# A change to a kernel

A Trainium2 kernel in Tile for eight cores. Each change is traced through the code before it is run; then its result is given, and at the end why.

## The reference

~~~python
import math
import jax, jax.numpy as jnp
from jax import lax
import numpy as np
D_MODEL = 1024
BATCH = 1
SEQ = 512
DEPTH = 1
CONV_C = 1024
CONV_W = 31
FOX_HEADS = 16
FOX_HD = 64
FOX_W = FOX_HEADS * FOX_HD
Q_BLOCK = 128
IN_SPLITS = (CONV_C, CONV_C, FOX_W, FOX_W, FOX_W, FOX_HEADS, D_MODEL, D_MODEL)
IN_COLS = sum(IN_SPLITS)
PEER_HEADS = 8
PEER_NKEYS = 128
PEER_EXPERTS = PEER_NKEYS * PEER_NKEYS
PEER_DK = 256
PEER_TOPK = 16
PEER_CHUNK = 128
EPS = 1e-6
NEG = -1e30
kernel_name = "hybrid_conv_fox_peer_block"
def rmsnorm(x, g):
    xf = x.astype(jnp.float32)
    y = xf * lax.rsqrt(jnp.mean(xf * xf, axis=-1, keepdims=True) + EPS)
    return (y * g.astype(jnp.float32)).astype(x.dtype)
def layernorm(x, g, b):
    xf = x.astype(jnp.float32)
    mu = jnp.mean(xf, axis=-1, keepdims=True)
    var = jnp.mean(jnp.square(xf - mu), axis=-1, keepdims=True)
    y = (xf - mu) * lax.rsqrt(var + EPS)
    return (y * g.astype(jnp.float32) + b.astype(jnp.float32)).astype(x.dtype)
def conformer_conv(z_val, z_gate, conv_w, conv_b, ln_g, ln_b, w_conv_out):
    z = z_val * jax.nn.sigmoid(z_gate)
    z = lax.conv_general_dilated(
        z, conv_w[:, None, :].astype(z.dtype), window_strides=(1,),
        padding=[(CONV_W - 1, 0)], dimension_numbers=("NWC", "WIO", "NWC"),
        feature_group_count=CONV_C) + conv_b
    z = layernorm(z, ln_g, ln_b)
    z = z * jax.nn.sigmoid(z)
    return z @ w_conv_out
def forgetting_attention(q, k, v, c):
    B, H, S, hd = q.shape
    nb = S // Q_BLOCK
    scale = 1.0 / math.sqrt(hd)
    qb = q.reshape(B, H, nb, Q_BLOCK, hd).transpose(2, 0, 1, 3, 4)
    cb = c.reshape(B, H, nb, Q_BLOCK).transpose(2, 0, 1, 3)
    kf = k.astype(jnp.float32)
    vf = v.astype(jnp.float32)
    kpos = jnp.arange(S)
    def one_block(args):
        qi, ci, i = args
        s = jnp.einsum("bhqd,bhkd->bhqk", qi.astype(jnp.float32), kf) * scale
        s = s + ci[..., :, None] - c[:, :, None, :]
        qpos = i * Q_BLOCK + jnp.arange(Q_BLOCK)
        mask = kpos[None, :] <= qpos[:, None]
        p = jax.nn.softmax(jnp.where(mask, s, NEG), axis=-1)
        return jnp.einsum("bhqk,bhkd->bhqd", p, vf)
    out = lax.map(one_block, (qb, cb, jnp.arange(nb)))
    return out.transpose(1, 2, 0, 3, 4).reshape(B, H, S, hd).astype(q.dtype)
def peer_ffn(h, peer_wq, peer_k1, peer_k2, peer_u, peer_v):
    B, S, D = h.shape
    T = B * S
    ht = h.reshape(T, D)
    q = (ht @ peer_wq).reshape(T, PEER_HEADS, PEER_DK).astype(jnp.float32)
    half = PEER_DK // 2
    s1 = jnp.einsum("thd,hnd->thn", q[..., :half], peer_k1.astype(jnp.float32))
    s2 = jnp.einsum("thd,hnd->thn", q[..., half:], peer_k2.astype(jnp.float32))
    v1, i1 = lax.top_k(s1, PEER_TOPK)
    v2, i2 = lax.top_k(s2, PEER_TOPK)
    cand = (v1[..., :, None] + v2[..., None, :]).reshape(T, PEER_HEADS, PEER_TOPK * PEER_TOPK)
    sc, pos = lax.top_k(cand, PEER_TOPK)
    e1 = jnp.take_along_axis(i1, pos // PEER_TOPK, axis=-1)
    e2 = jnp.take_along_axis(i2, pos % PEER_TOPK, axis=-1)
    experts = (e1 * PEER_NKEYS + e2).reshape(T, PEER_HEADS * PEER_TOPK)
    gates = jax.nn.softmax(sc, axis=-1).reshape(T, PEER_HEADS * PEER_TOPK)
    nc = T // PEER_CHUNK
    def chunk(args):
        hc, ec, gc = args
        u = peer_u[ec]
        a = jax.nn.gelu(jnp.einsum("ckd,cd->ck", u, hc).astype(jnp.float32)) * gc
        vv = peer_v[ec]
        return jnp.einsum("ck,ckd->cd", a.astype(vv.dtype), vv)
    out = lax.map(chunk, (ht.reshape(nc, PEER_CHUNK, D),
                          experts.reshape(nc, PEER_CHUNK, -1),
                          gates.reshape(nc, PEER_CHUNK, -1)))
    return out.reshape(B, S, D).astype(h.dtype)
def setup_float32(seed: int = 0) -> dict:
    key = jax.random.key(0)
    ks = jax.random.split(key, 20)
    f32 = jnp.float32
    D = D_MODEL
    nrm = lambda k, shape, s: jax.random.normal(k, shape, f32) * s
    return {
        "x": nrm(ks[0], (BATCH, SEQ, D), 1.0),
        "norm1_g": 1.0 + nrm(ks[1], (D,), 0.02),
        "w_in": nrm(ks[2], (D, IN_COLS), D ** -0.5),
        "conv_w": nrm(ks[3], (CONV_W, CONV_C), CONV_W ** -0.5),
        "conv_b": nrm(ks[4], (CONV_C,), 0.02),
        "conv_ln_g": 1.0 + nrm(ks[5], (CONV_C,), 0.02),
        "conv_ln_b": nrm(ks[6], (CONV_C,), 0.02),
        "w_conv_out": nrm(ks[7], (CONV_C, D), CONV_C ** -0.5),
        "fox_bf": 1.0 + 4.0 * jax.random.uniform(ks[8], (FOX_HEADS,), f32),
        "w_fox_out": nrm(ks[9], (FOX_W, D), FOX_W ** -0.5),
        "w_out": nrm(ks[10], (D, D), D ** -0.5),
        "norm2_g": 1.0 + nrm(ks[11], (D,), 0.02),
        "peer_wq": nrm(ks[12], (D, PEER_HEADS * PEER_DK), D ** -0.5),
        "peer_k1": nrm(ks[13], (PEER_HEADS, PEER_NKEYS, PEER_DK // 2), (PEER_DK // 2) ** -0.5),
        "peer_k2": nrm(ks[14], (PEER_HEADS, PEER_NKEYS, PEER_DK // 2), (PEER_DK // 2) ** -0.5),
        "peer_u": nrm(ks[15], (PEER_EXPERTS, D), D ** -0.5),
        "peer_v": nrm(ks[16], (PEER_EXPERTS, D), PEER_HEADS ** -0.5),
        "normf_g": 1.0 + nrm(ks[17], (D,), 0.02),
    }
def reference_float32(x, norm1_g, w_in, conv_w, conv_b, conv_ln_g, conv_ln_b, w_conv_out,
              fox_bf, w_fox_out, w_out, norm2_g, peer_wq, peer_k1, peer_k2,
              peer_u, peer_v, normf_g):
    B, S, D = x.shape
    idx = np.cumsum(IN_SPLITS)[:-1].tolist()
    for _ in range(DEPTH):
        h = rmsnorm(x, norm1_g)
        z = h @ w_in
        a_val, a_gate, q, k, v, f_logit, g_a, g_b = jnp.split(z, idx, axis=-1)
        ya = conformer_conv(a_val, a_gate, conv_w, conv_b, conv_ln_g, conv_ln_b, w_conv_out)
        heads = lambda t: t.reshape(B, S, FOX_HEADS, FOX_HD).transpose(0, 2, 1, 3)
        log_f = jax.nn.log_sigmoid(f_logit.astype(jnp.float32) + fox_bf.astype(jnp.float32))
        c = jnp.cumsum(log_f, axis=1).transpose(0, 2, 1)
        ob = forgetting_attention(heads(q), heads(k), heads(v), c)
        yb = ob.transpose(0, 2, 1, 3).reshape(B, S, FOX_W) @ w_fox_out
        mix = (jax.nn.sigmoid(g_a) * ya + jax.nn.sigmoid(g_b) * yb) @ w_out
        x = x + mix
        x = x + peer_ffn(rmsnorm(x, norm2_g), peer_wq, peer_k1, peer_k2, peer_u, peer_v)
    return rmsnorm(x, normf_g)
_drawn_inputs = setup_float32
def setup_float32(seed=0):
    import zlib
    import numpy as np
    out = dict(_drawn_inputs(seed))
    spreads = {}
    factors = {'norm1_g': 2.818,
     'conv_ln_g': 11.544,
     'conv_ln_b': 12.207,
     'normf_g': 8.245,
     'conv_b': 5.343,
     'norm2_g': 4.913}
    for name, (base, spread) in spreads.items():
        noise = np.random.default_rng([zlib.crc32(name.encode()), seed]).standard_normal(out[name].shape)
        drawn = base * np.exp(spread * noise) if base else spread * noise
        out[name] = __import__('jax').numpy.asarray(drawn.astype(out[name].dtype))
    for name, factor in factors.items():
        out[name] = (out[name] * factor).astype(out[name].dtype)
    return out
def setup_inputs():
    return {k: jnp.asarray(v).astype(jnp.bfloat16) for k, v in setup_float32(0).items()}
def reference(**inputs):
    out = reference_float32(**{k: v.astype(jnp.float32) for k, v in inputs.items()})
    return jax.tree.map(lambda v: v.astype(jnp.bfloat16), out)
~~~

## The kernel

This version passes the check below.

~~~python
from contextlib import ExitStack
import concourse.bass as bass
import concourse.tile as tile
from concourse import mybir
ALL = ("core_a", "core_b", "hbm")
BF = mybir.dt.bfloat16
F32 = mybir.dt.float32
U32 = mybir.dt.uint32
AF = mybir.ActivationFunctionType
OP = mybir.AluOpType
AX = mybir.AxisListType
def input_shard_spec():
    return {
        "conv_w": (None, ALL),
        "conv_b": (ALL,),
        "fox_bf": (ALL,),
        "peer_wq": (None, ALL),
        "peer_k1": (ALL, None, None),
        "peer_k2": (ALL, None, None),
        "peer_u": (ALL, None),
        "peer_v": (ALL, None),
    }
def bc(ap, shape):
    return ap.to_broadcast(shape)
def kernel(tc, ins, outs):
    nc = tc.nc
    with nc.allow_low_precision(reason="bf16 matmul operands"), ExitStack() as es:
        E = mybir.EngineType
        es.enter_context(tc.manual_schedule(engines={E.PE, E.Activation, E.DVE, E.SP}))
        _body(tc, nc, ins, outs[0], es)
def _body(tc, nc, ins, out, es):
    D, T, P = 1024, 512, 128
    EPS = 1e-6
    x = ins["x"].rearrange("b s d -> (b s) d")
    w_in = ins["w_in"]
    group = [list(range(8))]
    keep = es.enter_context(tc.sbuf_pool(name="keep", bufs=1))
    snd_g = keep.tile([P, 8, 2, 64], BF, name="snd_g")
    rcv_g = keep.tile([P, 8, 2, 64], BF, name="rcv_g")
    snd_c = keep.tile([P, 8, 64], BF, name="snd_c")
    rcv_c = keep.tile([P, 8, 64], BF, name="rcv_c")
    snd_o = keep.tile([P, 8, 64], BF, name="snd_o")
    rcv_o = keep.tile([P, 8, 64], BF, name="rcv_o")
    h2T = [keep.tile([P, 4, 64], BF, name=f"h2T{h}") for h in range(2)]
    h2all = [keep.tile([P, 8, 4, 64], BF, name=f"h2all{h}") for h in range(2)]
    scr = keep.tile([1, 8, 8], BF, name="scr")
    col = es.enter_context(ExitStack())
    ctx = {}
    ctx["cc"] = col.enter_context(tc.collective(
        replica_groups=group, shared_outs=[rcv_c[:], rcv_g[:], rcv_o[:], h2all[0][:], h2all[1][:]], sems=5))
    sem = list(ctx["cc"].sems)
    def send(k, dst, src, **pat):
        inc = ctx["cc"].remote_dma_broadcast_einops(dst[:], src, remote_sem=sem[k], **pat)
        return lambda: ctx["cc"].wait_inc(sem[k], inc, acquire=[dst[:]])
    late = es.enter_context(tc.sbuf_pool(name="late", bufs=1, side="right"))
    prestk = es.enter_context(ExitStack())
    pre = prestk.enter_context(tc.sbuf_pool(name="pre", bufs=1, side="right"))
    mid = es.enter_context(ExitStack())
    mp = mid.enter_context(tc.sbuf_pool(name="mid", bufs=1))
    early = es.enter_context(ExitStack())
    ep = early.enter_context(tc.sbuf_pool(name="early", bufs=1, side="right"))
    nc.scalar.preload_act_table_set("natural_log_exp_and_others")
    xt = [ep.tile([P, D], BF, name=f"xt{i}") for i in range(4)]
    for i in range(4):
        nc.sync.dma_start(out=xt[i][:], in_=x[i * P:(i + 1) * P, :])
    ident = keep.tile([P, P], BF, name="ident")
    nc.gpsimd.memset(ident[:], 0.0)
    nc.gpsimd.affine_select(out=ident[:], in_=ident[:], pattern=[[-1, P]], compare_op=OP.not_equal,
                            fill=1.0, base=0, channel_multiplier=1)
    g1row = keep.tile([8, P], BF, name="g1row")
    nc.scalar.dma_start(out=g1row[:], in_=ins["norm1_g"].rearrange("(k p) -> k p", p=P))
    def wcol(t, off, n):
        nc.sync.dma_start(out=t, in_=w_in[:, bass.ds(pid * n + off, n)].rearrange("(k p) c -> p k c", p=P))
    pid = nc.sync.partition_id()
    wt = {}
    def wproj(nm, off):
        wt[nm] = ep.tile([P, 8, P], BF, name="w_" + nm)
        wcol(wt[nm][:], off, P)
    wproj("q", 2048)
    w_v = ep.tile([P, 8, 130], BF, name="w_v")
    wcol(w_v[:, :, 128:130], 5120, 2)
    wcol(w_v[:, :, 0:128], 4096, P)
    wproj("k", 3072)
    wproj("ag", 1024)
    wproj("av", 0)
    wproj("ga", 5136)
    wproj("gb", 6160)
    x_own = keep.tile([64, D], BF, name="x_own")
    nc.sync.dma_start(out=x_own[:], in_=x[bass.ds(pid * 64, 64), :])
    wco = mp.tile([P, 8, D], BF, name="wco")
    wfo = mp.tile([P, 8, D], BF, name="wfo")
    wo = mp.tile([P, 8, D], BF, name="wo")
    def big(t, nm, k0=0, k1=8):
        for k in range(k0, k1):
            nc.sync.dma_start(out=t[:, k, :], in_=ins[nm][k * P:(k + 1) * P, :])
    big(wfo, "w_fox_out")
    big(wco, "w_conv_out")
    wq = keep.tile([P, 8, 256], BF, name="wq")
    kn = keep.tile([P, 2, P], BF, name="kn")
    gf = keep.tile([P, P], BF, name="gf")
    DEPS = D * EPS
    deps = keep.tile([P, 1], F32, name="deps")
    nc.vector.memset(deps[:], DEPS)
    cwrow = keep.tile([32, P], BF, name="cwrow")
    nc.gpsimd.dma_start(out=cwrow[0:31, :], in_=ins["conv_w"][:, :])
    nc.gpsimd.dma_start(out=cwrow[31:32, :], in_=ins["conv_b"][:].unsqueeze(0))
    bfb = keep.tile([P, 2], BF, name="bfb")
    nc.gpsimd.dma_start(out=bfb[:], in_=ins["fox_bf"][:].unsqueeze(0).to_broadcast([P, 2]))
    crow = keep.tile([24, P], BF, name="crow")
    for i, nm in enumerate(["norm2_g", "conv_ln_g", "conv_ln_b"]):
        nc.gpsimd.dma_start(out=crow[i * 8:i * 8 + 8, :], in_=ins[nm].rearrange("(k p) -> k p", p=P))
    warm = keep.tile([P, 512], BF, name="warm")
    nc.vector.memset(warm[:], 0.0)
    ones = keep.tile([P, P], BF, name="ones")
    nc.vector.memset(ones[:], 1.0)
    tri = keep.tile([P, 2, P], BF, name="tri")
    nc.gpsimd.memset(tri[:], -1.0)
    nc.gpsimd.affine_select(out=tri[:, 0, :], in_=tri[:, 0, :], pattern=[[1, P]], compare_op=OP.is_ge,
                            fill=0.0, base=0, channel_multiplier=-1)
    cmask = keep.tile([P, P], BF, name="cmask")
    nc.gpsimd.memset(cmask[:], 0.0)
    nc.gpsimd.affine_select(out=cmask[:], in_=cmask[:], pattern=[[-1, P]], compare_op=OP.is_ge,
                            fill=-1e30, base=0, channel_multiplier=1)
    iou = keep.tile([P, P], U32, name="iou")
    nc.gpsimd.iota(iou[:], pattern=[[1, P]], base=0, channel_multiplier=0)
    iota2 = keep.tile([P, P, 2], BF, name="iota2")
    nc.gpsimd.tensor_copy(iota2[:], bc(iou[:].unsqueeze(2), [P, P, 2]))
    M7, M14 = 0xFFFFFF80, 0xFFFFC000
    cst = keep.tile([P, 2], U32, name="cst")
    nc.vector.memset(cst[:, 0:1], M7)
    nc.vector.memset(cst[:, 1:2], M14)
    c3 = ep.tile([P, 4, 38], BF, name="c3")
    nc.gpsimd.memset(c3[:], 0.0)
    selb = keep.tile([38, 2, P], BF, name="selb")
    sela = keep.tile([38, 2], BF, name="sela")
    for o in (0, 32):
        r = slice(o, o + 6)
        nc.vector.tensor_add(sela[r], ident[r, o:o + 2], ident[r, o + 2:o + 4])
        nc.vector.tensor_add(sela[r], sela[r], ident[r, o + 4:o + 6])
        nc.vector.tensor_copy(selb[r], bc(sela[r].unsqueeze(2), [6, 2, P]))
    ps = es.enter_context(tc.psum_pool(name="ps", bufs=1))
    def acc(shape=(P, 512), dt=F32, tag="acc", bufs=4):
        return ps.tile(list(shape), dt, tag=tag, bufs=bufs, name="ps_" + tag)
    def trp(shape, dt=BF):
        return ps.tile(list(shape), dt, tag="tr", bufs=2, name="ps_tr")
    pw = acc()
    for _ in range(4):
        nc.tensor.matmul(pw[:], warm[:, 0:P], warm[:], start=True, stop=True)
    g1s = keep.tile([P, 8], F32, name="g1s")
    g1p = trp([P, 8])
    nc.tensor.transpose(g1p[:], g1row[:], ident[0:8, 0:8])
    nc.vector.tensor_scalar(g1s[:], g1p[:], 32.0, None, OP.mult)
    hT = ep.tile([P, 8, T], BF, name="hT")
    for i in range(4):
        pxa, pxb = trp([P, 5, P]), acc((P, 3, P), BF)
        for k in range(8):
            nc.tensor.transpose(pxa[:, k, :] if k < 5 else pxb[:, k - 5, :], xt[i][:, k * P:(k + 1) * P], ident[:])
        if i < 2:
            for _ in range(2):
                nc.tensor.matmul(pw[:], warm[:, 0:P], warm[:], start=True, stop=True)
        ts = slice(i * P, (i + 1) * P)
        nc.vector.tensor_tensor(hT[:, 0:5, ts], pxa[:], bc(g1s[:, 0:5].unsqueeze(2), [P, 5, P]), OP.mult)
        for k in range(5, 8):
            nc.scalar.activation(hT[:, k, ts], pxb[:, k - 5, :], AF.Copy, scale=g1s[:, k:k + 1])
    rt = ep.tile([P, 4], F32, name="rt")
    for i in range(4):
        sq = ep.tile([P, D], BF, name="sqx", tag="tmp2", bufs=2)
        if i % 2 == 0:
            nc.vector.scalar_tensor_tensor(sq[:], xt[i][:], 1.0, xt[i][:], OP.mult, OP.mult, accum_out=rt[:, i:i + 1])
        else:
            nc.scalar.activation(sq[:], xt[i][:], AF.Square, accum_out=rt[:, i:i + 1])
    nc.scalar.activation(rt[:], rt[:], AF.Ln, bias=deps[:])
    nc.scalar.activation(rt[:], rt[:], AF.Exp, scale=-0.5)
    def proj(w, p_=None, c=slice(0, T), ks=(0, 8)):
        p_ = p_ or acc()
        for k in range(*ks):
            nc.tensor.matmul(p_[:, c], w[:, k, :], hT[:, k, c], start=(k == 0), stop=(k == 7))
        return p_
    qT = ep.tile([P, T], BF, name="qT")
    kT = ep.tile([P, T], BF, name="kT")
    pq = proj(wt["q"])
    vv = ep.tile([P, 4, P], BF, name="vv")
    fz = ep.tile([P, 4, 2], F32, name="fz")
    pvs = []
    for b in range(2):
        pv = acc((P, 2, 130))
        for i in range(2):
            for k in range(8):
                nc.tensor.matmul(pv[:, i, :], hT[:, k, (2 * b + i) * P:(2 * b + i + 1) * P], w_v[:, k, :],
                                 start=(k == 0), stop=(k == 7))
        pvs.append(pv)
    cps = trp([P, 32])
    nc.tensor.transpose(cps[:], cwrow[:], ident[0:32, 0:32])
    for t in range(4):
        nc.vector.scalar_tensor_tensor(fz[:, t, :], pvs[t // 2][:, t % 2, 128:130], rt[:, t:t + 1], bfb[:], OP.mult, OP.add)
    fn = ep.tile([P, 4, 2], F32, name="fn")
    nc.vector.scalar_tensor_tensor(fn[:], fz[:], -1.0, fz[:], OP.mult, OP.min)
    rh = ep.tile([P, 2, 4], F32, name="rh")
    rhb = ep.tile([P, 4], BF, name="rhb")
    nc.vector.tensor_copy(rhb[:], rt[:])
    nc.vector.tensor_tensor(rh[:, 1], rt[:], rhb[:], OP.subtract)
    dgr = ep.tile([P, 2, 4, P], BF, name="dgr")
    for i in range(4):
        nc.vector.tensor_scalar(dgr[:, 0, i], ident[:], rt[:, i:i + 1], None, OP.mult)
        nc.gpsimd.tensor_scalar(dgr[:, 1, i], ident[:], rh[:, 1, i:i + 1], 1.0, OP.mult, OP.mult)
    cw = keep.tile([P, 31], F32, name="cw")
    nc.vector.tensor_scalar(cw[:], cps[:, 0:31], 0.5, None, OP.mult)
    cb = keep.tile([P, 1], F32, name="cb")
    nc.vector.tensor_copy(cb[:], cps[:, 31:32])
    NV, NA = 5, 5
    NP = NV + NA
    dg = ep.tile([P, 31 - NP, P], BF, name="dg")
    for k in range(31 - NP):
        nc.gpsimd.tensor_scalar(dg[:, k, :], ident[:], cw[:, NP + k:NP + k + 1], 1.0, OP.mult, OP.mult)
    def vcopy(t):
        nc.scalar.activation(vv[:, t, :], pvs[t // 2][:, t % 2, 0:128], AF.Copy, scale=rt[:, t:t + 1])
    vcopy(0)
    nc.scalar.activation(fn[:], fn[:], AF.Exp)
    nc.scalar.activation(fn[:], fn[:], AF.Ln, bias=1.0)
    vcopy(1)
    vcopy(2)
    vcopy(3)
    nc.scalar.preload_act_table_set("exp_and_others")
    fl = ep.tile([P, 4, 2], F32, name="fl")
    nc.vector.scalar_tensor_tensor(fl[:], fz[:], 0.0, fn[:], OP.min, OP.subtract)
    def split3(dst, src):
        nc.vector.tensor_copy(dst[:, :, 0, :], src[:])
        nc.vector.tensor_tensor(src[:], src[:], dst[:, :, 0, :], OP.subtract)
        nc.vector.tensor_copy(dst[:, :, 1, :], src[:])
        nc.vector.tensor_tensor(dst[:, :, 2, :], src[:], dst[:, :, 1, :], OP.subtract)
    l3 = ep.tile([P, 4, 3, 2], BF, name="l3")
    split3(l3, fl)
    pk = proj(wt["k"])
    prb = ps.tile([P, T], F32, tag="po", bufs=1, name="ps_o")
    for a in range(2):
        nc.tensor.matmul(prb[:], ones[:], dgr[:, a].rearrange("p i q -> p (i q)"), start=(a == 0), stop=(a == 1))
    rb = ep.tile([P, T], F32, name="rb")
    nc.scalar.copy(rb[:], prb[:])
    pcum = acc((P, 4, 6), tag="sm", bufs=1)
    for i in range(4):
        for a in range(i + 1):
            nc.tensor.matmul(pcum[:, i, :], tri[:, 0 if a == i else 1, :], l3[:, a].rearrange("p s h -> p (s h)"),
                             start=(a == 0), stop=(a == i))
    cs = ep.tile([P, 4, 2], F32, name="cs")
    nc.vector.reduce_sum(cs[:], pcum[:].rearrange("p i (s h) -> p i h s", h=2), AX.X)
    split3(c3[:, :, 0:6].rearrange("p i (s h) -> p i s h", h=2), cs)
    nc.vector.tensor_copy(c3[:, :, 32:38], c3[:, :, 0:6])
    nc.vector.scalar_tensor_tensor(qT[:], pq[:], 0.125, rb[:], OP.mult, OP.mult)
    nc.vector.tensor_tensor(kT[:], pk[:], rb[:], OP.mult)
    pag = proj(wt["ag"], trp([P, T], F32), ks=(0, 4))
    pn = trp([38, T])
    for i in range(4):
        nc.tensor.transpose(pn[:, i * P:(i + 1) * P], c3[:, i], ident[:])
    ncp = ep.tile([38, T], BF, name="ncp")
    nc.scalar.copy(ncp[:], pn[:])
    proj(wt["ag"], pag, ks=(4, 8))
    g2s = keep.tile([P, 8], F32, name="g2s")
    lgs = keep.tile([P, 8], F32, name="lgs")
    lbs = keep.tile([P, 8], F32, name="lbs")
    zc = ep.tile([P, T + 30], BF, name="zc")
    nc.gpsimd.memset(zc[:, 0:30], 0.0)
    tg = ep.tile([P, T], F32, name="tg", tag="tmp2", bufs=2)
    cacc = ep.tile([P, T], F32, name="cacc")
    pcvs = []
    def conv_v(k0, k1):
        for k in range(k0, k1):
            if k == 0:
                nc.vector.tensor_scalar(cacc[:], zc[:, 0:T], cw[:, 0:1], cb[:], OP.mult, OP.add)
            else:
                nc.vector.scalar_tensor_tensor(cacc[:], zc[:, k:k + T], cw[:, k:k + 1], cacc[:], OP.mult, OP.add)
    def conv_p(k0, k1):
        if k0 == 0:
            pcvs.append(acc(tag="sm", bufs=1))
        for k in range(k0, k1):
            nc.tensor.matmul(pcvs[0][:], dg[:, k, :], zc[:, NP + k:NP + k + T], start=(k == 0), stop=(k == 30 - NP))
    pacc = []
    def conv_a(n):
        for _ in range(n):
            k = NV + len(pacc)
            tp = ep.tile([P, T], F32, name="tp", bufs=3)
            nc.scalar.activation(tp[:], zc[:, k:k + T], AF.Copy, scale=cw[:, k:k + 1])
            if pacc:
                nc.gpsimd.tensor_tensor(tp[:], tp[:], pacc[-1][:], OP.add)
            pacc.append(tp)
    po = []
    prs = {}
    def att_s(p):
        qt = 3 - p
        N = (qt + 1) * P
        sps = [acc(), acc()]
        hh = [slice(0, 64), slice(64, 128)]
        for h in range(2):
            nc.tensor.matmul(sps[h][:, 0:N], qT[hh[h], qt * P:(qt + 1) * P], kT[hh[h], 0:N], start=True, stop=False)
        for h in range(2):
            nc.tensor.matmul(sps[h][:, 0:N], selb[h * 32:h * 32 + 6, h, :], ncp[h * 32:h * 32 + 6, 0:N], start=False, stop=False)
        for h in range(2):
            nc.tensor.matmul(sps[h][:, qt * P:N], ident[:], cmask[:], start=False, stop=True)
        nm = ep.tile([P, 2], F32, name="nm", bufs=2)
        for h in range(2):
            nc.vector.tensor_reduce(nm[:, h:h + 1], sps[h][:, 0:N], AX.X, OP.max, negate=True)
        prs[p] = (sps, nm)
    rss = {}
    def att_e(p):
        N = (4 - p) * P
        sps, nm = prs[p]
        rss[p] = ep.tile([P, 2], F32, name="rs", bufs=2)
        prs[p] = []
        for h in range(2):
            pr = ep.tile([P, T], BF, name="pr", bufs=4)
            nc.scalar.activation(pr[:, 0:N], sps[h][:, 0:N], AF.Exp, bias=nm[:, h:h + 1], accum_out=rss[p][:, h:h + 1])
            prs[p].append(pr)
    def att_n(p):
        N = (4 - p) * P
        for h in range(2):
            nc.vector.reciprocal(rss[p][:, h:h + 1], rss[p][:, h:h + 1])
            nc.vector.tensor_scalar(prs[p][h][:, 0:N], prs[p][h][:, 0:N], rss[p][:, h:h + 1], None, OP.mult)
    pts_ = {}
    def att_t(p):
        qt = 3 - p
        N = (qt + 1) * P
        pts_[p] = []
        for h in range(2):
            pt = trp([P, T])
            for kt in range(qt + 1):
                nc.tensor.transpose(pt[:, kt * P:(kt + 1) * P], prs[p][h][:, kt * P:(kt + 1) * P], ident[:])
            pts = ep.tile([P, T], BF, name="pts", bufs=4)
            if p == 0 and h or p == 1 and h:
                nc.vector.tensor_copy(pts[:, 0:N], pt[:, 0:N])
            else:
                nc.scalar.copy(pts[:, 0:N], pt[:, 0:N])
            pts_[p].append(pts)
    def att_v(p):
        qt = 3 - p
        if p == 0:
            po.append(ps.tile([P, T], F32, tag="po", bufs=1, name="ps_o"))
        for kt in range(qt + 1):
            for h in range(2):
                hs = slice(h * 64, h * 64 + 64)
                nc.tensor.matmul(po[0][hs, qt * P:(qt + 1) * P], vv[:, kt, hs], pts_[p][h][:, kt * P:(kt + 1) * P],
                                 start=(kt == 0), stop=(kt == qt))
    def gate_out(i, p_):
        nc.vector.tensor_tensor(snd_g[:, :, i, :], p_[:].rearrange("p (s t) -> p s t", s=8),
                                rb[:].rearrange("p (s t) -> p s t", s=8), OP.mult)
    ln = {}
    def ln_a():
        mps = acc((P, 64), tag="sm", bufs=1)
        for k in range(8):
            nc.tensor.matmul(mps[:], ones[:], rcv_c[:, k, :], start=(k == 0), stop=(k == 7))
        mean = pre.tile([P, 64], F32, name="mean")
        nc.vector.tensor_scalar(mean[:], mps[:], 1.0 / D, None, OP.mult)
        xc = pre.tile([P, 8, 64], F32, name="xc", tag="f", bufs=2)
        nc.vector.tensor_tensor(xc[:], rcv_c[:], bc(mean[:].unsqueeze(1), [P, 8, 64]), OP.subtract)
        xq = pre.tile([P, 8, 64], BF, name="xq")
        nc.scalar.activation(xq[:], xc[:], AF.Square)
        xc2 = pre.tile([P, 8, 64], F32, name="xc2", tag="f", bufs=2)
        nc.gpsimd.tensor_tensor(xc2[:], xc[:], bc(lgs[:].unsqueeze(2), [P, 8, 64]), OP.mult)
        ln["xc"], ln["xq"] = xc2, xq
    def ln_b():
        vps = acc((P, 64), tag="sm", bufs=1)
        for k in range(8):
            nc.tensor.matmul(vps[:], ones[:], ln["xq"][:, k, :], start=(k == 0), stop=(k == 7))
        rstd = pre.tile([P, 64], F32, name="rstd")
        nc.scalar.activation(rstd[:], vps[:], AF.Ln, bias=deps[:])
        nc.scalar.activation(rstd[:], rstd[:], AF.Exp, scale=-0.5)
        ln["rstd"] = rstd
    def ln_c():
        xc, rstd = ln["xc"], ln["rstd"]
        nc.vector.tensor_tensor(xc[:], xc[:], bc(rstd[:].unsqueeze(1), [P, 8, 64]), OP.mult)
        nc.vector.tensor_tensor(xc[:], xc[:], bc(lbs[:].unsqueeze(2), [P, 8, 64]), OP.add)
    def ln_d():
        xc = ln["xc"]
        ex = pre.tile([P, 8, 64], F32, name="ex", tag="f", bufs=2)
        nc.scalar.activation(ex[:], xc[:], AF.Tanh)
        yT = pre.tile([P, 8, 64], BF, name="yT")
        nc.vector.scalar_tensor_tensor(yT[:], ex[:], 1.0, xc[:], OP.add, OP.mult)
        ln["yT"] = yT
    UT = [keep.tile([P, 8, P], BF, name=f"UT{j}") for j in range(16)]
    U3 = ins["peer_u"].rearrange("(j p) d -> p j d", p=P)
    def uload(j):
        nc.sync.dma_start(out=UT[j][:].rearrange("p k e -> p (k e)"), in_=U3[:, j, :])
    uts = {}
    def utr(j):
        uts[j] = []
        for b in range(2):
            pt = trp([P, 4, P]) if j % 2 else acc((P, 4, P), BF)
            for k in range(4):
                nc.tensor.transpose(pt[:, k, :], UT[j][:, b * 4 + k, :], ident[:])
            uts[j].append(pt)
    def uev(j, engs=(0, 1)):
        for b in range(2):
            if engs[b]:
                nc.scalar.copy(UT[j][:, 4 * b:4 * b + 4, :], uts[j][b][:])
            else:
                nc.vector.tensor_copy(UT[j][:, 4 * b:4 * b + 4, :], uts[j][b][:])
    def after(k, ap):
        nc.sync.dma_start(out=scr[0:1, k, :], in_=ap)
    s16 = keep.tile([P, 240], BF, name="s16")
    nc.gpsimd.memset(s16[:], 0.0)
    nc.gpsimd.tensor_copy(s16[:, 112:128], ident[:, 0:16])
    for r in range(1, 8):
        nc.gpsimd.tensor_add(s16[:, 112:128], s16[:, 112:128], ident[:, r * 16:(r + 1) * 16])
    quad = keep.tile([P, 8, 16], F32, name="quad")
    nc.gpsimd.tensor_copy(quad[:], bc(s16[:, 112:128].unsqueeze(1), [P, 8, 16]))
    nc.vector.tensor_tensor(tg[:], pag[:], rb[:], OP.mult)
    nc.scalar.activation(tg[:], tg[:], AF.Tanh, scale=0.5)
    att_s(0)
    pav = proj(wt["av"], ps.tile([P, T], F32, tag="po", bufs=1, name="ps_o"))
    att_e(0)
    att_n(0)
    nc.vector.scalar_tensor_tensor(tg[:], tg[:], 1.0, pav[:], OP.add, OP.mult)
    nc.vector.tensor_tensor(zc[:, 30:], tg[:], rb[:], OP.mult)
    att_s(1)
    att_t(0)
    att_e(1)
    uload(0)
    uload(1)
    big(wo, "w_out", 0, 4)
    conv_p(0, 4)
    att_v(0)
    conv_v(0, 1)
    conv_a(3)
    att_n(1)
    att_s(2)
    conv_p(4, 7)
    conv_v(1, 2)
    att_e(2)
    att_t(1)
    conv_a(1)
    att_n(2)
    att_s(3)
    att_e(3)
    conv_p(7, 10)
    conv_v(2, 3)
    att_v(1)
    att_t(2)
    conv_a(1)
    conv_p(10, 13)
    att_n(3)
    conv_v(3, 5)
    att_v(2)
    att_t(3)
    conv_p(13, 31 - NP)
    nc.vector.tensor_tensor(cacc[:], cacc[:], pacc[-1][:], OP.add)
    nc.vector.tensor_tensor(snd_c[:], pcvs[0][:].rearrange("p (s t) -> p s t", s=8), cacc[:].rearrange("p (s t) -> p s t", s=8), OP.add)
    w_c = send(0, rcv_c, snd_c[:], rearrange="R p S t -> S p R t")
    att_v(3)
    nc.vector.tensor_copy(snd_o[:], po[0][:].rearrange("p (s t) -> p s t", s=8))
    w_o = send(2, rcv_o, snd_o[:], rearrange="R p S t -> S p R t")
    nc.scalar.preload_act_table_set("natural_log_exp_and_others")
    cpg = trp([P, 24])
    nc.tensor.transpose(cpg[:], crow[:], ident[0:24, 0:24])
    nc.vector.tensor_scalar(g2s[:], cpg[:, 0:8], 32.0, None, OP.mult)
    nc.vector.tensor_scalar(lgs[:], cpg[:, 8:16], 16.0, None, OP.mult)
    nc.vector.tensor_scalar(lbs[:], cpg[:, 16:24], 0.5, None, OP.mult)
    xps = trp([P, 8, 64])
    for k in range(8):
        nc.tensor.transpose(xps[:, k, :], x_own[:, k * P:(k + 1) * P], ident[0:64, 0:64])
    xoT = pre.tile([P, 8, 64], BF, name="xoT")
    nc.vector.tensor_copy(xoT[:], xps[:])
    after(1, snd_o[0:1, 0, 0:8])
    big(wo, "w_out", 4, 8)
    pga = proj(wt["ga"])
    gate_out(0, pga)
    pgb = proj(wt["gb"], ks=(0, 2))
    w_c()
    ln_a()
    proj(wt["gb"], pgb, ks=(2, 8))
    gate_out(1, pgb)
    ln_b()
    w_g = send(1, rcv_g, snd_g[:], rearrange="R p S i t -> S p R i t")
    early.close()
    w_o()
    after(2, snd_g[0:1, 0, 1, 0:8])
    nc.sync.dma_start(out=wq[:], in_=ins["peer_wq"].rearrange("(k p) c -> p k c", p=P))
    nc.sync.dma_start(out=kn[:, 0], in_=ins["peer_k1"][0])
    nc.sync.dma_start(out=kn[:, 1], in_=ins["peer_k2"][0])
    for j in range(2, 10):
        uload(j)
    nc.scalar.preload_act_table_set("exp_and_others")
    ln_c()
    ln_d()
    pyb = acc((P, 8, 64))
    for m in range(8):
        for k in range(8):
            nc.tensor.matmul(pyb[:, m, :], wfo[:, k, m * P:(m + 1) * P], rcv_o[:, k, :], start=(k == 0), stop=(k == 7))
    w_g()
    tgg = pre.tile([P, 8, 2, 64], BF, name="tgg")
    nc.scalar.activation(tgg[:], rcv_g[:], AF.Tanh, scale=0.5)
    nc.scalar.preload_act_table_set("natural_log_exp_and_others")
    utr(0)
    uev(0, (0, 1))
    utr(1)
    uev(1, (0, 1))
    yT = ln["yT"]
    pya = [acc((P, 4, 64)), acc((P, 4, 64))]
    for m in range(8):
        for k in range(8):
            nc.tensor.matmul(pya[m // 4][:, m % 4, :], wco[:, k, m * P:(m + 1) * P], yT[:, k, :], start=(k == 0), stop=(k == 7))
    mb = pre.tile([P, 8, 64], F32, name="mb", tag="f", bufs=2)
    nc.vector.scalar_tensor_tensor(mb[:], tgg[:, :, 1, :], 1.0, pyb[:], OP.add, OP.mult)
    ma = pre.tile([P, 8, 64], F32, name="ma", tag="f", bufs=2)
    mix = [pre.tile([P, 4, 64], BF, name=f"mix{h}") for h in range(2)]
    for h in range(2):
        c = slice(4 * h, 4 * h + 4)
        nc.vector.scalar_tensor_tensor(ma[:, c], tgg[:, c, 0, :], 1.0, pya[h][:], OP.add, OP.mult)
        nc.vector.tensor_add(mix[h][:], ma[:, c], mb[:, c])
    px = acc((P, 8, 64))
    for h in range(2):
        for m in range(8):
            for k in range(4):
                nc.tensor.matmul(px[:, m, :], wo[:, 4 * h + k, m * P:(m + 1) * P], mix[h][:, k, :],
                                 start=(h + k + m == 0), stop=(h + k + m == 11))
    x2 = late.tile([P, 8, 64], F32, name="x2")
    nc.vector.scalar_tensor_tensor(x2[:], px[:], 0.5, xoT[:], OP.mult, OP.add)
    mid.close()
    vp = es.enter_context(tc.sbuf_pool(name="vp", bufs=1, reuse_waits="tile"))
    V = [vp.tile([P, D], BF, name=f"V{j}") for j in range(16)]
    grcv = [vp.tile([P, 8, 16, 16], BF, name=f"grcv{i}") for i in range(4)]
    junk = pre.tile([P, 8, 64], BF, name="junk")
    nc.scalar.activation(junk[:], x2[:], AF.Square)
    utr(2)
    utr(3)
    utr(4)
    pp = acc((P, 64), tag="sm", bufs=1)
    for k in range(8):
        nc.tensor.matmul(pp[:], ones[:], junk[:, k, :], start=(k == 0), stop=(k == 7))
    rr = late.tile([P, 64], F32, name="rr")
    x2g = late.tile([P, 8, 64], F32, name="x2g")
    nc.vector.tensor_tensor(x2g[:], x2[:], bc(g2s[:].unsqueeze(2), [P, 8, 64]), OP.mult)
    uev(2, (0, 1))
    uev(3, (0, 0))
    utr(5)
    nc.scalar.activation(rr[:], pp[:], AF.Ln, bias=deps[:])
    nc.scalar.activation(rr[:], rr[:], AF.Exp, scale=-0.5)
    w_h = []
    for h in range(2):
        c = slice(4 * h, 4 * h + 4)
        nc.vector.tensor_tensor(h2T[h][:], x2g[:, c], bc(rr[:].unsqueeze(1), [P, 4, 64]), OP.mult)
        w_h.append(send((3, 4)[h], h2all[h], h2T[h][:], repeat="R p k t -> S p R k t"))
    uev(4, (1, 1))
    after(0, h2T[1][0:1, 0, 0:8])
    for j in range(10, 16):
        uload(j)
    x2s = late.tile([P, 2, 4, 8, 16], BF, name="x2s")
    x2v = x2[:].rearrange("p q (i t) -> p i q t", i=4)
    nc.gpsimd.tensor_copy(x2s[:, 0], x2v)
    nc.gpsimd.tensor_tensor(x2s[:, 1], x2v, x2s[:, 0], OP.subtract)
    uev(5)
    for j in range(6, 10):
        utr(j)
        uev(j)
    ptk = trp([P, 2, P])
    for a in range(2):
        nc.tensor.transpose(ptk[:, a, :], kn[:, a, :], ident[:])
    kTT = late.tile([P, 2, P], BF, name="kTT")
    nc.vector.tensor_copy(kTT[:], ptk[:])
    w_h[0]()
    pqq = [acc(), acc()]
    for a in range(2):
        for k in range(4):
            nc.tensor.matmul(pqq[a][:], wq[:, k, a * P:(a + 1) * P], h2all[0][:, :, k, :], start=(k == 0), stop=False)
    w_h[1]()
    col.close()
    prestk.close()
    fin = es.enter_context(tc.sbuf_pool(name="fin", bufs=1, side="right", reuse_waits="tile"))
    rcv_e = fin.tile([P, 3, 64], BF, name="rcv_e")
    prcv = [fin.tile([P, 8, P], BF, name=f"prcv{i}") for i in range(3)]
    prcv.append([fin.tile([P, n], BF, name=f"prcv3{o}") for o, n in ((0, 512), (512, 256), (768, 256))])
    orcv = [fin.tile([P, D], BF, name=f"orcv{i}") for i in range(4)]
    aT = fin.tile([P, 16, 4, P], BF, name="aT")
    ctx["cc"] = col.enter_context(tc.collective(
        replica_groups=group, shared_outs=[rcv_e[:], *[t[:] for t in grcv], *[t[:] for t in [*prcv[:3], *prcv[3]]], *[t[:] for t in orcv]],
        sems=15))
    sem[5:] = list(ctx["cc"].sems)
    qTT = late.tile([P, 2, 512], BF, name="qTT")
    for a in range(2):
        for k in range(4, 8):
            nc.tensor.matmul(pqq[a][:], wq[:, k, a * P:(a + 1) * P], h2all[1][:, :, k - 4, :], start=False, stop=(k == 7))
        nc.scalar.copy(qTT[:, a, :], pqq[a][:])
    for j in range(16):
        nc.sync.dma_start(out=V[j][:], in_=ins["peer_v"][j * P:(j + 1) * P, :])
    for h in range(8):
        nc.sync.dma_start(out=gf[h * 16:(h + 1) * 16, :],
                          in_=ins["normf_g"][h * P:(h + 1) * P].unsqueeze(0).to_broadcast([16, P]))
    sc = fin.tile([P, 4, 2, P], F32, name="sc")
    for b in range(2):
        psc = acc((P, 2, 2, P))
        for i in range(2):
            for a in range(2):
                nc.tensor.matmul(psc[:, i, a, :], qTT[:, a, (2 * b + i) * P:(2 * b + i + 1) * P], kTT[:, a, :],
                                 start=True, stop=True)
        nc.vector.scalar_tensor_tensor(
            sc[:, 2 * b:2 * b + 2].rearrange("p i a n -> p (i a) n").bitcast(U32),
            psc[:].rearrange("p i a n -> p (i a) n").bitcast(U32), cst[:, 0:1],
            bc(iou[:].unsqueeze(1), [P, 4, P]), OP.bitwise_and, OP.bitwise_or)
    v16 = late.tile([P, 4, 2, 16], F32, name="v16")
    sc2 = fin.tile([P, 4, 2, P], F32, name="sc2")
    for i in range(4):
        for a in range(2):
            nc.vector.max(v16[:, i, a, 0:8], sc[:, i, a, :])
            nc.vector.match_replace(sc2[:, i, a, :], v16[:, i, a, 0:8], sc[:, i, a, :], -3e38)
            nc.vector.max(v16[:, i, a, 8:16], sc2[:, i, a, :])
    m1 = late.tile([P, 4], F32, name="m1")
    nc.vector.scalar_tensor_tensor(m1[:], v16[:, :, 0, 0], 1.0, v16[:, :, 1, 0], OP.add, OP.add)
    va = late.tile([P, 4, 16], F32, name="va")
    nc.vector.tensor_tensor(va[:], v16[:, :, 0, :], bc(m1[:].unsqueeze(2), [P, 4, 16]), OP.subtract)
    ib = late.tile([P, 4, 2, 16], U32, name="ib")
    nc.vector.tensor_scalar(ib[:, :, 0, :], v16[:, :, 0, :].bitcast(U32), 127, 7, OP.bitwise_and, OP.logical_shift_left)
    nc.vector.tensor_scalar(ib[:, :, 1, :], v16[:, :, 1, :].bitcast(U32), 127, None, OP.bitwise_and)
    NC = 50
    cand = late.tile([P, 4, NC], F32, name="cand")
    cidx = late.tile([P, 4, NC], U32, name="cidx")
    o = 0
    for a0, na, nb in ((0, 1, 16), (1, 1, 8), (2, 1, 5), (3, 1, 4), (4, 1, 3), (5, 3, 2), (8, 8, 1)):
        n = na * nb
        for dst, sa, sb, op in ((cand, va[:], v16[:, :, 1, :], OP.add), (cidx, ib[:, :, 0, :], ib[:, :, 1, :], OP.bitwise_or)):
            d = dst[:, :, o:o + n]
            if na == 1:
                i0, i1 = bc(sa[:, :, a0:a0 + 1], [P, 4, nb]), sb[:, :, 0:nb]
            elif nb == 1:
                i0, i1 = sa[:, :, a0:a0 + na], bc(sb[:, :, 0:1], [P, 4, na])
            else:
                d = d.rearrange("p i (a b) -> p i a b", b=nb)
                i0, i1 = bc(sa[:, :, a0:a0 + na].unsqueeze(3), [P, 4, na, nb]), bc(sb[:, :, 0:nb].unsqueeze(2), [P, 4, na, nb])
            nc.vector.tensor_tensor(d, i0, i1, op)
        o += n
    nc.vector.scalar_tensor_tensor(cand[:].bitcast(U32), cand[:].bitcast(U32), cst[:, 1:2], cidx[:], OP.bitwise_and, OP.bitwise_or)
    c16 = late.tile([P, 4, 16], F32, name="c16")
    cand2 = late.tile([P, 4, NC], F32, name="cand2")
    for i in range(4):
        nc.vector.max(c16[:, i, 0:8], cand[:, i, :])
        nc.vector.match_replace(cand2[:, i, :], c16[:, i, 0:8], cand[:, i, :], -3e38)
        nc.vector.max(c16[:, i, 8:16], cand2[:, i, :])
    ek = late.tile([P, 3, 4, 16], BF, name="ek")
    ei = late.tile([P, 2, 4, 16], U32, name="ei")
    nc.vector.tensor_scalar(ei[:, 0], c16[:].bitcast(U32), 7, 127, OP.logical_shift_right, OP.bitwise_and)
    nc.vector.tensor_scalar(ei[:, 1], c16[:].bitcast(U32), 127, None, OP.bitwise_and)
    nc.vector.tensor_copy(ek[:, 0:2], ei[:])
    ge = late.tile([P, 4, 16], F32, name="ge")
    nc.vector.tensor_tensor(ge[:], c16[:], bc(c16[:, :, 0:1], [P, 4, 16]), OP.subtract)
    def gates():
        nc.scalar.activation(ge[:], ge[:], AF.Exp)
        nc.scalar.preload_act_table(AF.Gelu_apprx_tanh)
        gs = late.tile([P, 4], F32, name="gs")
        nc.vector.reduce_sum(gs[:], ge[:], AX.X)
        nc.vector.reciprocal(gs[:], gs[:])
        nc.vector.tensor_tensor(ek[:, 2], ge[:], bc(gs[:].unsqueeze(2), [P, 4, 16]), OP.mult)
    def hu(j):
        pa = acc((P, 8, 64))
        for k in range(8):
            nc.tensor.matmul(pa[:], UT[j][:, k, :], h2all[k // 4][:, :, k % 4, :], start=(k == 0), stop=(k == 7))
        nc.scalar.activation(aT[:, j].rearrange("p i (r t) -> p i r t", r=8),
                             pa[:].rearrange("p r (i t) -> p i r t", i=4), AF.Gelu_apprx_tanh)
    esnd = late.tile([16, 8, 3, 64], BF, name="esnd")
    def idx_send():
        pe0 = trp([16, 2, T])
        pe1 = trp([16, T])
        for c in range(3):
            for i in range(4):
                d = (pe0[:, c, :] if c < 2 else pe1[:])[:, i * P:(i + 1) * P]
                nc.tensor.transpose(d, ek[:, c, i, :], ident[:])
        for c in range(3):
            s = pe0[:, c, :] if c < 2 else pe1[:]
            nc.vector.tensor_copy(esnd[:, :, c, :], s.rearrange("k (s t) -> k s t", s=8))
        send(5, rcv_e, esnd[:], rearrange="R k S c t -> S (R k) c t")()
    gw = {}
    def onehot(i):
        oa = fin.tile([P, 8, P, 2], BF, name="oa", bufs=2)
        ob = fin.tile([P, 8, P, 2], BF, name="ob", bufs=2)
        shp = [P, 8, P, 2]
        io = bc(iota2[:].unsqueeze(1), shp)
        e = [bc(rcv_e[:, c, i * 16:(i + 1) * 16].rearrange("p (b u) -> p b u", u=2).unsqueeze(2), shp) for c in range(3)]
        nc.vector.tensor_tensor(oa[:], io, e[1], OP.is_equal)
        nc.vector.tensor_tensor(ob[:], io, e[0], OP.is_equal)
        nc.vector.tensor_tensor(ob[:], ob[:], e[2], OP.mult)
        gw[i] = (oa, ob)
    def gmat(i):
        oa, ob = gw[i]
        gsn = fin.tile([P, 8, 16, 16], BF, name="gsn", bufs=2)
        gv = gsn[:].rearrange("p s j t -> p (s j) t")
        for tq in range(4):
            pg = acc((P, 4, P))
            for u in range(4):
                t = tq * 4 + u
                nc.tensor.matmul(pg[:, u, :], oa[:, t // 2, :, t % 2], ob[:, t // 2, :, t % 2], start=True, stop=True)
            nc.scalar.copy(gv[:, :, tq * 4:tq * 4 + 4], pg[:].rearrange("p u e -> p e u"))
        gw[i] = send(6 + i, grcv[i], gsn[:], rearrange="R p S j t -> S p R j t")
    def gmul(i):
        gw[i]()
        av = aT[:, :, i, :].rearrange("p j (r t) -> p j r t", r=8)
        nc.vector.tensor_tensor(av, av, grcv[i][:].rearrange("p r j t -> p j r t"), OP.mult)
    psn = {}
    def vpart(i, o, n, mids={}):
        if o == 0:
            psn[i] = fin.tile([P, D], BF, name="psnd", bufs=2)
        pv_ = acc((P, n))
        for j in range(16):
            if j in mids:
                mids[j]()
            nc.tensor.matmul(pv_[:], aT[:, j, i, :], V[j][:, o:o + n], start=(j == 0), stop=(j == 15))
        if n == 256:
            nc.scalar.copy(psn[i][:, o:o + n], pv_[:])
        else:
            nc.scalar.copy(psn[i][:, o:o + 256], pv_[:, 0:256])
            nc.vector.tensor_copy(psn[i][:, o + 256:o + n], pv_[:, 256:n])
    def vsend(i, part=None):
        if part is None:
            gw[i] = send(10 + i, prcv[i], psn[i][:], rearrange="R (S t) (q f) -> S (q t) R f", sizes={"q": 8})
        else:
            o, n = ((0, 512), (512, 256), (768, 256))[part]
            gw[3, part] = send((13, 18, 19)[part], prcv[3][part], psn[3][:, o:o + n], rearrange="R (S t) f -> S (R t) f")
    tl = {}
    def tail_a(i):
        py = trp([P, P], F32)
        for a in range(2):
            nc.tensor.matmul(py[:], x2s[:, a, i].rearrange("p q t -> p (q t)"), ident[:], start=(a == 0), stop=(a == 1 and i < 3))
        if i < 3:
            gw[i]()
            red = late.tile([P, P], F32, name="red", bufs=2)
            nc.vector.tensor_reduce(red[:], prcv[i][:].rearrange("p r f -> p f r"), AX.X, OP.add)
            y = late.tile([P, P], F32, name="y", bufs=2)
            nc.vector.tensor_tensor(y[:], py[:], red[:], OP.add)
            py = y
        else:
            for q in range(8):
                part, o = ((0, 0), (1, 4), (2, 6))[(q >= 4) + (q >= 6)]
                if q == o:
                    gw[3, part]()
                nc.tensor.matmul(py[:], s16[:, 112 - 16 * q:240 - 16 * q], prcv[3][part][:, (q - o) * P:(q - o + 1) * P],
                                 start=False, stop=(q == 7))
        jk = late.tile([P, P], BF, name="jk")
        st = late.tile([P, 1], F32, name="st", bufs=2)
        nc.scalar.activation(jk[:], py[:], AF.Square, accum_out=st[:])
        tl[i] = (py, st)
    def tail_b(i):
        y, st = tl[i]
        pq_ = acc((P, 1), tag="sm", bufs=1)
        nc.tensor.matmul(pq_[:], quad[:].rearrange("p q m -> p (q m)"), st[:], start=True, stop=True)
        rf = late.tile([P, 1], F32, name="rf", bufs=2)
        nc.scalar.activation(rf[:], pq_[:], AF.Ln, bias=deps[:])
        nc.scalar.activation(rf[:], rf[:], AF.Exp, scale=-0.5)
        osn = fin.tile([P, P], BF, name="osn", bufs=2)
        nc.vector.scalar_tensor_tensor(osn[:], y[:], rf[:], gfs[:], OP.mult, OP.mult)
        send(14 + i, orcv[i], osn[:], repeat="R (q t) f -> S (R t) (q f)", sizes={"q": 8})()
        nc.sync.dma_start(out=out.rearrange("b (r i t) f -> (b i) r t f", r=8, i=4)[i], in_=orcv[i][:])
    nc.scalar.preload_act_table(AF.Gelu_apprx_tanh)
    for j in range(5):
        hu(j)
    utr(10)
    uev(10, (1, 1))
    hu(5)
    utr(11)
    uev(11, (0, 0))
    gates()
    hu(6)
    idx_send()
    utr(12)
    uev(12, (1, 1))
    hu(7)
    utr(13)
    uev(13, (1, 1))
    hu(8)
    utr(14)
    uev(14, (1, 1))
    hu(9)
    utr(15)
    uev(15, (1, 1))
    onehot(0)
    hu(10)
    gmat(0)
    hu(11)
    onehot(1)
    hu(12)
    gmat(1)
    hu(13)
    onehot(2)
    gmat(2)
    hu(14)
    onehot(3)
    hu(15)
    gmat(3)
    nc.scalar.preload_act_table_set("natural_log_exp_and_others")
    gfs = keep.tile([P, P], F32, name="gfs")
    nc.vector.tensor_scalar(gfs[:], gf[:], 32.0, None, OP.mult)
    for i in range(4):
        gmul(i)
    for i in range(3):
        vpart(i, 0, 512)
        if i > 0:
            tail_a(i - 1)
        vpart(i, 512, 512, {10: lambda: tail_b(i - 1)} if i > 0 else {})
        vsend(i)
    vpart(3, 0, 512, {10: lambda: tail_a(2)})
    vsend(3, 0)
    vpart(3, 512, 256, {4: lambda: tail_b(2)})
    vsend(3, 1)
    vpart(3, 768, 256)
    vsend(3, 2)
    tail_a(3)
    tail_b(3)
~~~

## The check

Each version is built for the chip and then run in the instruction-level simulator with its race detector on. The run must end, and the outputs must be finite and agree with the reference within bounds. A version can fail by a data race, a semaphore race, a deadlock, NaN or inf, wrong values, a read of memory that it has not written, or a refusal by the build. The simulator fills memory that was never written with NaN and refuses most reads of bytes that still belong to an earlier tile. Tile gives a tile its slot at its first write; tiles of one tag take their slots in the order in which the code first writes them, while other ready work may be reordered; a deadlock over slots is found when the kernel is built.

## Change 1, to the kernel above

~~~diff
--- before.py
+++ after.py
@@ -144,7 +144,7 @@
     def trp(shape, dt=BF):
         return ps.tile(list(shape), dt, tag="tr", bufs=2, name="ps_tr")
     pw = acc()
-    for _ in range(4):
+    for _ in range(5):
         nc.tensor.matmul(pw[:], warm[:, 0:P], warm[:], start=True, stop=True)
     g1s = keep.tile([P, 8], F32, name="g1s")
     g1p = trp([P, 8])
@@ -155,9 +155,6 @@
         pxa, pxb = trp([P, 5, P]), acc((P, 3, P), BF)
         for k in range(8):
             nc.tensor.transpose(pxa[:, k, :] if k < 5 else pxb[:, k - 5, :], xt[i][:, k * P:(k + 1) * P], ident[:])
-        if i < 2:
-            for _ in range(2):
-                nc.tensor.matmul(pw[:], warm[:, 0:P], warm[:], start=True, stop=True)
         ts = slice(i * P, (i + 1) * P)
         nc.vector.tensor_tensor(hT[:, 0:5, ts], pxa[:], bc(g1s[:, 0:5].unsqueeze(2), [P, 5, P]), OP.mult)
         for k in range(5, 8):
@@ -309,17 +306,17 @@
             pr = ep.tile([P, T], BF, name="pr", bufs=4)
             nc.scalar.activation(pr[:, 0:N], sps[h][:, 0:N], AF.Exp, bias=nm[:, h:h + 1], accum_out=rss[p][:, h:h + 1])
             prs[p].append(pr)
-    def att_n(p):
+    def att_n(p, hs=(0, 1)):
         N = (4 - p) * P
-        for h in range(2):
+        for h in hs:
             nc.vector.reciprocal(rss[p][:, h:h + 1], rss[p][:, h:h + 1])
             nc.vector.tensor_scalar(prs[p][h][:, 0:N], prs[p][h][:, 0:N], rss[p][:, h:h + 1], None, OP.mult)
     pts_ = {}
-    def att_t(p):
+    def att_t(p, hs=(0, 1)):
         qt = 3 - p
         N = (qt + 1) * P
-        pts_[p] = []
-        for h in range(2):
+        pts_.setdefault(p, [])
+        for h in hs:
             pt = trp([P, T])
             for kt in range(qt + 1):
                 nc.tensor.transpose(pt[:, kt * P:(kt + 1) * P], prs[p][h][:, kt * P:(kt + 1) * P], ident[:])
@@ -366,14 +363,19 @@
     def ln_c():
         xc, rstd = ln["xc"], ln["rstd"]
         nc.vector.tensor_tensor(xc[:], xc[:], bc(rstd[:].unsqueeze(1), [P, 8, 64]), OP.mult)
-        nc.vector.tensor_tensor(xc[:], xc[:], bc(lbs[:].unsqueeze(2), [P, 8, 64]), OP.add)
+        for h in range(2):
+            c = slice(4 * h, 4 * h + 4)
+            nc.vector.tensor_tensor(xc[:, c], xc[:, c], bc(lbs[:, c].unsqueeze(2), [P, 4, 64]), OP.add)
     def ln_d():
         xc = ln["xc"]
         ex = pre.tile([P, 8, 64], F32, name="ex", tag="f", bufs=2)
-        nc.scalar.activation(ex[:], xc[:], AF.Tanh)
-        yT = pre.tile([P, 8, 64], BF, name="yT")
-        nc.vector.scalar_tensor_tensor(yT[:], ex[:], 1.0, xc[:], OP.add, OP.mult)
-        ln["yT"] = yT
+        ln["yT"] = []
+        for h in range(2):
+            c = slice(4 * h, 4 * h + 4)
+            nc.scalar.activation(ex[:, c], xc[:, c], AF.Tanh)
+            yT = pre.tile([P, 4, 64], BF, name=f"yT{h}")
+            nc.vector.scalar_tensor_tensor(yT[:], ex[:, c], 1.0, xc[:, c], OP.add, OP.mult)
+            ln["yT"].append(yT)
     UT = [keep.tile([P, 8, P], BF, name=f"UT{j}") for j in range(16)]
     U3 = ins["peer_u"].rearrange("(j p) d -> p j d", p=P)
     def uload(j):
@@ -406,16 +408,15 @@
     att_s(0)
     pav = proj(wt["av"], ps.tile([P, T], F32, tag="po", bufs=1, name="ps_o"))
     att_e(0)
-    att_n(0)
+    att_n(0, (0,))
     nc.vector.scalar_tensor_tensor(tg[:], tg[:], 1.0, pav[:], OP.add, OP.mult)
     nc.vector.tensor_tensor(zc[:, 30:], tg[:], rb[:], OP.mult)
+    att_n(0, (1,))
     att_s(1)
-    att_t(0)
+    att_t(0, (0,))
+    conv_p(0, 4)
+    att_t(0, (1,))
     att_e(1)
-    uload(0)
-    uload(1)
-    big(wo, "w_out", 0, 4)
-    conv_p(0, 4)
     att_v(0)
     conv_v(0, 1)
     conv_a(3)
@@ -493,9 +494,11 @@
     uev(1, (0, 1))
     yT = ln["yT"]
     pya = [acc((P, 4, 64)), acc((P, 4, 64))]
-    for m in range(8):
-        for k in range(8):
-            nc.tensor.matmul(pya[m // 4][:, m % 4, :], wco[:, k, m * P:(m + 1) * P], yT[:, k, :], start=(k == 0), stop=(k == 7))
+    for h in range(2):
+        for m in range(8):
+            for k in range(4):
+                nc.tensor.matmul(pya[m // 4][:, m % 4, :], wco[:, 4 * h + k, m * P:(m + 1) * P], yT[h][:, k, :],
+                                 start=(h + k + m % 4 == 0), stop=(h + k + m % 4 == 7))
     mb = pre.tile([P, 8, 64], F32, name="mb", tag="f", bufs=2)
     nc.vector.scalar_tensor_tensor(mb[:], tgg[:, :, 1, :], 1.0, pyb[:], OP.add, OP.mult)
     ma = pre.tile([P, 8, 64], F32, name="ma", tag="f", bufs=2)
@@ -631,11 +634,11 @@
         nc.vector.max(c16[:, i, 0:8], cand[:, i, :])
         nc.vector.match_replace(cand2[:, i, :], c16[:, i, 0:8], cand[:, i, :], -3e38)
         nc.vector.max(c16[:, i, 8:16], cand2[:, i, :])
-    ek = late.tile([P, 3, 4, 16], BF, name="ek")
+    ek = late.tile([P, 4, 3, 16], BF, name="ek")
     ei = late.tile([P, 2, 4, 16], U32, name="ei")
     nc.vector.tensor_scalar(ei[:, 0], c16[:].bitcast(U32), 7, 127, OP.logical_shift_right, OP.bitwise_and)
     nc.vector.tensor_scalar(ei[:, 1], c16[:].bitcast(U32), 127, None, OP.bitwise_and)
-    nc.vector.tensor_copy(ek[:, 0:2], ei[:])
+    nc.vector.tensor_copy(ek[:, :, 0:2].rearrange("p i c k -> p c i k"), ei[:])
     ge = late.tile([P, 4, 16], F32, name="ge")
     nc.vector.tensor_tensor(ge[:], c16[:], bc(c16[:, :, 0:1], [P, 4, 16]), OP.subtract)
     def gates():
@@ -644,25 +647,20 @@
         gs = late.tile([P, 4], F32, name="gs")
         nc.vector.reduce_sum(gs[:], ge[:], AX.X)
         nc.vector.reciprocal(gs[:], gs[:])
-        nc.vector.tensor_tensor(ek[:, 2], ge[:], bc(gs[:].unsqueeze(2), [P, 4, 16]), OP.mult)
+        nc.vector.tensor_tensor(ek[:, :, 2], ge[:], bc(gs[:].unsqueeze(2), [P, 4, 16]), OP.mult)
     def hu(j):
         pa = acc((P, 8, 64))
         for k in range(8):
             nc.tensor.matmul(pa[:], UT[j][:, k, :], h2all[k // 4][:, :, k % 4, :], start=(k == 0), stop=(k == 7))
         nc.scalar.activation(aT[:, j].rearrange("p i (r t) -> p i r t", r=8),
                              pa[:].rearrange("p r (i t) -> p i r t", i=4), AF.Gelu_apprx_tanh)
-    esnd = late.tile([16, 8, 3, 64], BF, name="esnd")
+    esnd = late.tile([48, 8, 64], BF, name="esnd")
     def idx_send():
-        pe0 = trp([16, 2, T])
-        pe1 = trp([16, T])
-        for c in range(3):
-            for i in range(4):
-                d = (pe0[:, c, :] if c < 2 else pe1[:])[:, i * P:(i + 1) * P]
-                nc.tensor.transpose(d, ek[:, c, i, :], ident[:])
-        for c in range(3):
-            s = pe0[:, c, :] if c < 2 else pe1[:]
-            nc.vector.tensor_copy(esnd[:, :, c, :], s.rearrange("k (s t) -> k s t", s=8))
-        send(5, rcv_e, esnd[:], rearrange="R k S c t -> S (R k) c t")()
+        pe = trp([48, T])
+        for i in range(4):
+            nc.tensor.transpose(pe[:, i * P:(i + 1) * P], ek[:, i].rearrange("p c k -> p (c k)"), ident[:])
+        nc.vector.tensor_copy(esnd[:].rearrange("p s t -> p (s t)"), pe[:])
+        send(5, rcv_e, esnd[:], rearrange="R (c k) S t -> S (R k) c t", sizes={"c": 3})()
     gw = {}
     def onehot(i):
         oa = fin.tile([P, 8, P, 2], BF, name="oa", bufs=2)
~~~

### Trace

1. Hunks in the diff's order.
 - Warm-up: four matmuls into `pw` become five. The two extra `pw` matmuls for `i < 2` in the transpose loop go. Tag `acc`.
 - `att_n` and `att_t` gain `hs`; `pts_` is filled through `setdefault`. Tags `pr`, `tr`, `pts`.
 - `ln_c` and `ln_d` work in halves of four blocks; `yT` becomes two tiles `yT0`, `yT1` of [128,4,64].
 - Attention schedule: `att_n(0)` and `att_t(0)` are split by head, `conv_p(0, 4)` moves between the heads, and `uload(0)`, `uload(1)`, `big(wo, "w_out", 0, 4)` are deleted.
 - `pya`: loop nest becomes h, m, k, with new start/stop conditions. Two `acc` banks.
 - `ek` becomes [128,4,3,16]; its two writers use new views.
 - `esnd` becomes [48,8,64]; `idx_send` uses one `tr` tile and four transposes; the pattern of send 5 changes.

2. Warm-up. `pw` has no reader in either version. The five matmuls each have start and stop set and run before the `pxb` tiles take `acc` slots. Dropping the later writes only ends the life of `pw` sooner. Closed.

3. `hs` splitting. Does each head still get its row normalised before its transpose? On DVE the order is `att_n(0, (0,))`, the `tg` product, the `zc` write, `att_n(0, (1,))`, then the reductions of `att_s(1)`. On PE: `att_s(1)` matmuls, transposes of `prs[0][0]`, `conv_p(0, 4)`, transposes of `prs[0][1]`. Each transpose has its writer earlier in the code. `pts_[0]` receives h=0 and then h=1, so `pts_[p][h]` in `att_v(0)` indexes correctly. For p = 1, 2, 3 the default `hs=(0, 1)` gives the old sequence.

4. Could the moved `conv_p(0, 4)` make a wait cycle? It takes the single `sm` slot, whose earlier tile `pcum` was last read by the `reduce_sum` into `cs`, long before. Its input `zc` is written on DVE before `att_n(0, (1,))`. The DVE copy of `pts` for h=1 waits for PE transposes that follow `conv_p`, and `conv_p` waits only for earlier DVE work and the Pool-made `dg`. No cycle. The accumulation `pcvs[0]` stays open in its own bank while the `tr` transposes run, and by the PSUM page of the Trainium skill a flag clears only the bank it writes. Closed.

5. `ln` halves. `bc(lbs[:, c].unsqueeze(2), [P, 4, 64])` matches `xc[:, c]`. Tag `f` with two slots: `xc`, `xc2`, `ex`, `mb`, `ma`. `ex` takes the slot of the first `xc`, whose readers (`xq`, `xc2`) precede it. `mb` takes the slot of `xc2`, last read by the second `yT` operation, already issued on DVE. The two `yT` tiles hold 512 bytes each, 1024 in total, as before. Closed.

6. `pya` flags. First trip h=0, m=0, k=0: sum 0, start. At m=1, k=0: sum 1, no start; the columns 64 to 127 have clear bits since the m=0 start cleared the bank, so the first write overwrites and k=1..3 add. At m=4, k=0: m % 4 = 0, start on the second tile, another bank. For h=1 the sum is at least 1, so no start and all columns add. The stop comes at h=1, k=3, m=3 and m=7. `wco` row block `4 * h + k` pairs with `yT[h][:, k]`. This is the single-`first_mm` idiom that the PSUM page allows for disjoint columns. Values are unchanged.

7. The deleted loads: who now writes `UT[0]`, `UT[1]` and `wo[:, 0:4]`? The removed lines are
 `uload(0)`, `uload(1)`, `big(wo, "w_out", 0, 4)`.
 No `+` line carries any of them. Remaining calls of `uload` are `for j in range(2, 10)` and `for j in range(10, 16)`, so j = 0 and 1 are absent. The remaining load of `wo` is `big(wo, "w_out", 4, 8)`, that is k = 4, 5, 6, 7. Could they have been put back between the hunks? The headers rule it out: the schedule hunk goes from 16 lines to 15 at offset +2, leaving +1, and the next hunk starts at 493 old, 494 new. Nothing was inserted between.

8. The readers remain. After `w_g()` the code runs `utr(0)`, whose
 `nc.tensor.transpose(pt[:, k, :], UT[j][:, b * 4 + k, :], ident[:])`
 reads `UT[0]` for b=0, k=0. Its only writer is then `uev(0, ...)`, which copies the transposes' own result back, so the first access is a read. `utr(1)` does the same with `UT[1]`. Later `px` multiplies `wo[:, 4 * h + k, ...]`; for h=0 that is k = 0..3, never loaded. Is there any other write, such as a memset of `UT` or `wo`? None. `UT` lives in `keep` and `wo` in `mid`, each under its own name, so no other tile supplies the bytes. This fault holds on every schedule.

9. `ek`. `ek[:, :, 0:2]` rearranged to "p c i k" is [128,2,4,16], matching `ei`; `ek[:, :, 2]` is [128,4,16], matching `ge`. `ek[:, i]` flattened is 48 contiguous columns, so the transpose yields row c * 16 + k. `pe` [48,512] bf16 is 1024 bytes, inside one bank, with even runs as the PSUM page needs for a 2-byte transpose. The DVE copy reads 48 partitions and lands in `esnd`, 1024 bytes per partition.

10. Send 5: "R (c k) S t -> S (R k) c t" with c = 3. The destination is partition R * 16 + k, column block c, which is what `onehot` reads. The source splits its partitions into c and k. The DMA page of the Trainium skill warns that an SBUF pattern stepping partitions in a later dimension mis-addresses; whether the helper issues one DMA per c is not printed, so this stays open. It lies after `utr(0)` either way.

11. Weighing. The attention split, `ln` halves, `pya` flags and `ek` layout hold. Step 7 is certain, and step 8's transpose of `UT[0]` comes first, ahead of `px` with `wo[:, 0:4]` and of the open send pattern. The operand is memory that nothing wrote. If the read were let through, the fill would carry NaN on, so E is the second label; the read of unwritten memory is itself the earlier event. The forecast is a failure by that read.

Verdict before the run: it reads memory that it has not written, or goes out of bounds (chance of passing: 2 in 100).

### Result

The version produced NaN or inf.

~~~text
concourse.bass_interp.WorkerFailure: Worker process crashed during simulation: 1 (exit code 1), 3 (exit code 1), 4 (exit code 1), 5 (exit code 1), 7 (exit code 1), 8 (exit code 1)
Worker 1 raised bass_rust.NonfiniteError: ps_acc_867 has 65536 nan elements, 100%
(The other workers' errors are in this exception's `raised`, and on stderr.)
~~~

## Trying a fix

Steps 7 and 8 found this fault. On Worker 1, `ps_acc_867` has 65536 elements, 128 × 4 × 128, which fits the first `acc` tile of `utr(0)`, transposing the never-loaded `UT[0]`; 100% NaN is the fill. All three removed loads must return before their readers.

~~~diff
--- before.py
+++ after.py
@@ -418,4 +418,7 @@
     att_t(0, (1,))
     att_e(1)
+    uload(0)
+    uload(1)
+    big(wo, "w_out", 0, 4)
     att_v(0)
     conv_v(0, 1)
~~~

The loads write `UT[0]`, `UT[1]` and `wo[:, 0:4]` well before `utr(0)` and `px`, on the SP queue as in the passing kernel; no space is added, since all three tiles already exist. The hidden risk is send 5, whose source splits 48 partitions into c and k: the version reached the simulator, so it builds, but its values or its semaphore count could still be wrong. The other hunks hold, so a pass is likely. Chance of passing: 88 in 100.

The patched version passed the check.

The run confirms that the three loads cure the fault; the patched version was not run on a chip. The size in the message does not by itself name the tile: the second `acc` tile of `utr(0)` and `px`, 128 × 8 × 64, also have 65536 elements. Each of them depends on a load that was removed. It keeps every other hunk of the change and gives up only the deletion of the loads. No run tested send 5 or any other hunk alone, so none is proven singly. `UT[0]` and `UT[1]` could also be loaded by widening `for j in range(2, 10)` to `range(10)`, which still stands before `utr(0)`.

## Why change 1 failed

The deciding rule comes from the check's statement of the simulator and from the code: memory that was never written is filled with NaN, so bytes that the result depends on must have been written before, here by a load. Before the change, the three load lines after `att_e(1)` did that. A chip is harmed too, as the printed code shows: no DMA ever brings these expert rows and half of `w_out` in, so the products would use leftover bytes and the output would be wrong (not run).

The trace in hindsight. The cause was right, but the predicted kind of failure was not: a refused read was forecast, and the run reported NaN. Steps 7 and 8 decided it.

Step 11 is false in "the read of unwritten memory is itself the earlier event": the run ended in a `NonfiniteError` on a PSUM tile, so the PE's read of `UT[0]` raised nothing and its NaN went on. Step 11 had named that NaN path as second choice.

Step 4's "only" is too narrow: `conv_p(0, 4)` also reads columns 10 to 29 of `zc`, which `nc.gpsimd.memset(zc[:, 0:30], 0.0)` writes. That memset waits for none of the moved work, so no cycle follows.

Recounted and sound: the flags of step 6 (start at sum 0, stop at 7), the 1024 bytes of step 9, and the hunk offsets of step 7.

Step 10 left the helper's handling of send 5 open, on an unprinted line. The patched version keeps that send and passed, so the doubt closes for the simulator only.

To carry over. When a change moves a compute call and drops the load lines beside it, list every reader of each dropped load and find the writer that remains. If the simulator fills unwritten bytes with NaN, the report may come only at a later tile that the NaN reaches.
